# A change to a kernel

A Trainium2 kernel in raw Bass. Each change is traced through the code before it is run; then its result is given, and at the end why.

## The inputs

From the reference program:

~~~python
D_MODEL = 1024
BATCH = 1
SEQ = 256
DEPTH = 1
D_MIX = D_MODEL
ATT_HEADS = 8
ATT_KV_HEADS = 2
ATT_HEAD_DIM = D_MIX // 16
ATT_WIDTH = ATT_HEADS * ATT_HEAD_DIM
ATT_KV_WIDTH = ATT_KV_HEADS * ATT_HEAD_DIM
WINDOW = 128
MLSTM_HEADS = 4
MLSTM_WIDTH = D_MIX - ATT_WIDTH
MLSTM_HEAD_DIM = MLSTM_WIDTH // MLSTM_HEADS
MLSTM_CHUNK = 64
QK_CONV_WIDTH = 4
IN_COLS = ATT_WIDTH + 2 * ATT_KV_WIDTH + 4 * MLSTM_WIDTH + 2 * MLSTM_HEADS
X_HEADS = 4
X_HEAD_DIM = D_MODEL // X_HEADS
MEM_LEN = 256
D_FF = 2816
FFN_CONV_WIDTH = 3
RMS_EPS = 1e-6
NEG_BIG = -1e30
DEPTH_2 = 2
N_MIXERS = 4
LN_EPS = 1e-5
NEG_INF = -1e30
BIG = 1e9
D_FF_2 = -(-8 * D_MODEL // (3 * 256)) * 256
CONV_WIDTH = 31
NSA_HEAD_DIM = 64
NSA_HEADS = D_MODEL // NSA_HEAD_DIM
NSA_KV_GROUPS = 4
NSA_CMP_BLOCK = 32
NSA_CMP_STRIDE = 16
NSA_SLC_BLOCK = 64
NSA_TOP_N = 16
NSA_LOCAL_BLOCKS = 2
NSA_WINDOW = 512
NSA_Q_CHUNK = 32
ROPE_THETA = 500000.0
ROPE_DIMS = NSA_HEAD_DIM // 4
S5_GROUP = 16
S5_STATE = 64
def setup_inputs(seed=0):
    out = dict(first_inputs(seed))
    for name, value in second_inputs(seed + 1).items():
        if name != "x":
            out[name + "_2"] = value
    return out
def setup_inputs(seed=0):
    import zlib
    import numpy as np
    out = dict(_drawn_inputs(seed))
    spreads = {}
    factors = {'norm_mix_g': 5.297,
     'conv_qk_b': 8.0,
     'attn_sinks': 2.783,
     'norm_xattn_g': 8.0,
     'norm_mem_g': 8.0,
     'norm_ffn_g': 3.213,
     'conv_ffn_b': 4.577,
     'norm_mix_2': 3.796,
     'norm_ffn_2': 3.145,
     'conv_b_in_2': 3.833,
     'conv_ln_g_2': 3.6,
     'conv_ln_b_2': 4.326,
     'nsa_q_gain_2': 8.0,
     'nsa_k_gain_2': 8.0,
     'nsa_cmp_pos_2': 35.148,
     'nsa_cmp_b1_2': 27.48}
    for name, (base, spread) in spreads.items():
        noise = np.random.default_rng([zlib.crc32(name.encode()), seed]).standard_normal(out[name].shape)
        drawn = base * np.exp(spread * noise) if base else spread * noise
        out[name] = jnp.asarray(drawn.astype(out[name].dtype))
    for name, factor in factors.items():
        out[name] = (out[name] * factor).astype(out[name].dtype)
    return out
~~~

## The kernel

This version passes the check below. Parts that the changes do not touch are left out, as marked.

~~~python
from contextlib import ExitStack
import numpy as np
import concourse.bass as bass
from concourse import mybir
F32 = mybir.dt.float32
F32R = mybir.dt.float32r
BF16 = mybir.dt.bfloat16
I32 = mybir.dt.int32
ACT = mybir.ActivationFunctionType
ALU = mybir.AluOpType
AX = mybir.AxisListType
P = 128
D = 1024
T = 256
KT = D // P
NT = T // P
HALF = 64
ATT_HEADS, ATT_KV, ATT_DIM = 8, 2, 64
ATT_W = ATT_HEADS * ATT_DIM
WINDOW = 128
ML_HEADS, ML_DIM = 4, 128
ML_W = ML_HEADS * ML_DIM
QK_TAPS = 4
X_HEADS, X_DIM = 4, 256
FF = 2816
# ... lines 26 to 33 stand in the diff
N_CMP = (T - CMP_BLOCK) // CMP_STRIDE + 1
CMP_W = 16
# ... lines 36 to 49 left out
VECS = [
# ... lines 51 to 57 stand in the diff
VEC_AT = {}
VEC_N = 0
for _name, _n in VECS:
# ... lines 61 to 67 stand in the diff
    at, n = {}, 0
# ... lines 69 to 74 left out
WEIGHTS = {
    "w_gates": (KT, GATE_COLS), "w_in": (KT, PAIR), "w_out": (KT, PAIR), "wq_x": (KT, PAIR),
    "wkv_x": (KT, PAIR), "wo_x": (KT, PAIR), "w_up": (KT, PAIR), "w_down": (FT_PART, P),
    "ffn_in_0": (KT, PAIR), "ffn_out_0": (FT_PART, P), "ffn_in_1": (KT, PAIR), "ffn_out_1": (FT_PART, P),
# ... lines 79 to 85 stand in the diff
    + [("w_up", i) for i in range(FT)] + [("w_down", i) for i in range(2 * KT)]
    + [("conv_in", i) for i in range(8)] + [("conv_out", i) for i in range(4)]
# ... lines 88 to 116 left out
def unit_tables():
    at, released, low, halves, dve, pool = {}, [], [], 0, 0, 0
# ... lines 119 to 145 left out
UNIT_AT, UNIT_RELEASED, UNIT_LOW = unit_tables()
# ... lines 147 to 149 left out
SWA_VALUES = [5, 6, 6, 7]
# ... lines 151 to 153 left out
CROSS_VALUES = [3, 5, 3, 5]
# ... lines 155 to 163 left out
def running(counts):
# ... lines 165 to 167 left out
        out.append(total)
# ... lines 169 to 175 stand in the diff
gates_done gate_forget gate_log gate_softplus gate_scanned gate_a gate_turned gate_cols
swa_scored swa_top swa_exp swa_scaled swa_turned swa_pt_act swa_pt_dve swa_valued swa_hi swa_lo
mqk_conv mqk_tanh mqk_done mo_tanh mo_done
ml_exponent ml_qk ml_end ml_exp ml_end_exp ml_score ml_summed ml_abs ml_out ml_hi ml_lo
x_scored x_top x_exp x_scaled x_turned x_pt x_valued x_hi x_lo
# ... lines 181 to 187 stand in the diff
cmp_zero cmp_pos nsa_zero cmp_clear cmp_first cmp_tanh_in cmp_tanh cmp_hidden cmp_second cmp_kept
# ... lines 189 to 191 left out
class Steps:
    def __init__(self, sem):
        self.sem, self.n = sem, 0
    def add(self, instruction):
        self.n += 1
        return instruction.then_inc(self.sem, 1)
def build(nc, dram, out_dram):
    ctx = ExitStack()
    with ctx:
        def sb(name, width, dt=F32, scope=ctx):
            return scope.enter_context(nc.sbuf_tensor(name, [P, width], dt))
        S = {n: ctx.enter_context(nc.semaphore(n)) for n in SIGNALS}
        raw_ring = sb("raw_ring", RAW_SLOTS * UNIT)
        high_ring = sb("high_ring", SPLIT_SLOTS * UNIT, F32R)
        low_ring = sb("low_ring", SPLIT_SLOTS * UNIT, F32R)
        x = sb("x", KT * T)
        squares = sb("squares", KT * T)
# ... lines 209 to 215 stand in the diff
        pos_i = rope_cos[:, :].bitcast(I32)
        norm_diag = sb("norm_diag", NT * P)
        scale_rows = sb("scale_rows", T)[:, :]
        banks = [ctx.enter_context(nc.psum_tensor(f"bank{i}", [P, BANK], F32)) for i in range(8)]
# ... lines 220 to 223 left out
        def vec(name, i=0, n=1):
            return vecs[:, VEC_AT[name] + i:VEC_AT[name] + i + n]
        def const(name):
            table, at = (c32, C32_AT) if name in C32_AT else (c16, C16_AT)
            a, n = at[name]
            return table[:, a:a + n]
# ... lines 230 to 243 left out
        col_a, col_b, col_c, col_d, token_scale = (column(NT) for _ in range(5))
# ... lines 245 to 247 left out
        kv_scope, mix_scope = ExitStack(), ExitStack()
# ... lines 249 to 258 left out
        mqk = sb("mqk", 8 * T, F32, mix_scope)
        mqkt = tiles(mqk, 8)
# ... lines 261 to 267 stand in the diff
        swa_pt = vc[:, 2 * BANK:4 * BANK]
        wide = T + P
        expw, scw = ([gate_rows[:, (2 * i + j) * wide:(2 * i + j + 1) * wide] for i in range(2)] for j in range(2))
# ... lines 271 to 294 left out
        conf_scope = ExitStack()
        U_PAD = CONV_TAPS - 1
        u = sb("u", KT * (U_PAD + T), F32, conf_scope)[:, :].rearrange("p (k t) -> p k t", k=KT)
        conv, conv_th, conv_spare = (sb(n, w, F32, conf_scope)[:, :] for n, w in
# ... lines 299 to 311 stand in the diff
        q, kz, vz = nsa_buf("q", KT * T), nsa_buf("k", 2 * 2 * 2 * T), nsa_buf("v", NT * 2 * 2 * 2 * P)
        nsa_small = nsa_buf("small", SMALL)
        csrc = [nsa_buf("compress0", 3 * T), squares[:, 5 * T:8 * T]]
        o = Operand("nsa_o", KT, nsa_scope)
# ... lines 316 to 322 stand in the diff
        qt = tiles(q)
        kzt = kz.rearrange("p (b g r t) -> p b g r t", b=2, g=2, r=2)
        vzt = vz.rearrange("p (k b r g d) -> p k b r g d", k=NT, b=2, r=2, g=2)
# ... lines 326 to 340 left out
        def unit_view(ring, slot, name):
            kt, cols = WEIGHTS[name]
# ... lines 343 to 358 left out
        def two(p):
            return slice(2 * p, 2 * p + 2)
        def kept(eng, name, n):
            who, value = LINEAR_READ[LINEAR_AT[name, n]]
            eng.wait_ge(S["lin_read_" + who], value)
        def sync_program(sp):
            def load(n):
                name, i = ORDER[n]
                if n >= RAW_SLOTS:
                    by_dve, by_pool = UNIT_LOW[n - RAW_SLOTS]
                    sp.wait_ge(S["weights_lo"], by_dve)
                    if shared_with_pool(n - RAW_SLOTS):
                        sp.wait_ge(S["weights_lo_pool"], by_pool)
                s = n % RAW_SLOTS
                sp.dma_start(unit_view(raw_ring, s, name), dram[name][i]).then_inc(S[f"slot{s}_in"], 16)
            sp.dma_start(vecs[:, :], dram["vecs"]).then_inc(S["vecs_in"], 16)
            load(0)
            for i in range(4):
                cols = slice(2 * i * T, 2 * (i + 1) * T)
                sp.dma_start(x[:, cols], dram["x"][:, cols]).then_inc(S[f"x{i}_in"], 16)
# ... lines 379 to 385 stand in the diff
            sp.dma_start(pos_i, dram["positions"]).then_inc(S["positions_in"], 16)
            for n in range(RAW_SLOTS, len(ORDER)):
                load(n)
            for i in range(4):
                kept(sp, "down2", i)
                cols = slice(2 * i * T, 2 * (i + 1) * T)
                sp.dma_start(out_dram[:, cols], x[:, cols]).then_inc(S["stored"], 16)
            sp.wait_ge(S["stored"], 64)
        def tensor_program(pe):
            waited = set()
            def mm(out, lhs, rhs, start, stop):
                return pe.matmul(out, lhs, rhs, start=start, stop=stop, skip_group_check=True)
# ... lines 398 to 449 left out
            def ones_sums(bank, src, k0, first, stop):
                m = None
                for k in range(2):
                    for t in range(NT):
                        m = mm(bank[:, t:t + 1], src[:, k0 + k, t * P:(t + 1) * P], const("ones")[:, 0:1],
                               first and k == 0 and t == 0, stop and k == 1)
                return m
            def spread(bank, at):
                mm(bank[:, at:at + P], const("ones"), norm_diag[:, 0:P], True, True)
                return mm(bank[:, at + P:at + 2 * P], const("ones"), norm_diag[:, P:2 * P], True, True)
# ... lines 460 to 471 left out
            def swa_scores(n):
                t, g = SWA[n]
                half, keys = slice(g * HALF, (g + 1) * HALF), (t + 1) * P
# ... lines 475 to 523 left out
            def mlstm_scores(hd):
                pick = const("pick")[G, hd * P:(hd + 1) * P]
                ex, qk, em = banks[3], banks[4], banks[5]
                if hd == 0:
                    pe.wait_ge(S["gate_scanned"], 2)
                    pe.wait_ge(S["swa_pt_act"], 4)
                    pe.wait_ge(S["swa_pt_dve"], 2)
# ... lines 531 to 539 stand in the diff
                qt_, kt_ = mqkt[:, hd, :], mqkt[:, 4 + hd, :]
                mm(qk[:, 0:T], kt_[:, 0:P], qt_, True, True)
# ... lines 542 to 548 stand in the diff
                pe.wait_ge(S["ml_score"], hd + 1)
                if hd == 0:
                    kept(pe, "mv1", 1)
# ... lines 552 to 624 left out
            def twice_rows():
                pe.wait_ge(S["twice_diag"], 2)
                spread(banks[3], 0).then_inc(S["twice_spread"], 1)
# ... lines 628 to 662 stand in the diff
                m.then_inc(S["conv_squares_summed"], 1)
                pe.wait_ge(S["conv_root_diag"], 2)
                spread(banks[2], T).then_inc(S["conv_root_spread"], 1)
# ... lines 666 to 668 left out
                unit = UNIT_AT["conv_out", 0]
# ... lines 670 to 681 left out
            def rot_spread(r):
                ex, bank = spares[r % 4], banks[4 + r % 2]
# ... lines 684 to 689 left out
            def rot_turn(r):
# ... lines 691 to 694 left out
                mm(bank[:, :], const("rotate"), raws[r % 4], True, True).then_inc(S["rot_turned"], 1)
            def compress_first(c):
# ... lines 697 to 701 left out
                if c == 1:
                    pe.wait_ge(S["norm_rows"], 6)
                    kept(pe, "nsa_in", 1)
                    pe.wait_ge(S["w1_in"], 16)
                else:
                    pe.wait_ge(S["rot_done"], 1)
                    pe.wait_ge(S["cmp_kept"], 1)
                    pe.wait_ge(S["w1_in"], 32)
                for l in range(CMP_BLOCK):
                    m = mm(view, w[:, l, :], s3[:, :, l:l + span:CMP_STRIDE], l == 0, l == CMP_BLOCK - 1)
# ... lines 712 to 717 stand in the diff
                else:
                    pe.wait_ge(S["cmp_hidden"], 2)
                    m = mm(banks[2][:, T:T + 2 * N_CMP].rearrange("p (g n) -> p g n", g=2), w2[:, 0:P], hid_v[:, :, 0:N_CMP], True, True)
# ... lines 721 to 779 left out
            def nsa_project():
                unit, split = UNIT_AT["nsa_out", 0], [None, None]
# ... lines 782 to 798 left out
            def nsa():
                unit = UNIT_AT["nsa_in", 0]
# ... lines 801 to 849 left out
            for k in range(KT):
                ready(k)
# ... lines 852 to 858 stand in the diff
                m = mm3(lin_bank("ak", 0)[:, 0:T], (hi[:, k, 0:P], lo[:, k, 0:P]), (h.hi[:, k, :], h.lo[:, k, :]),
# ... lines 860 to 889 left out
            unit = UNIT_AT["wkv_x", 0]
# ... lines 891 to 928 left out
        def vector_program(dve):
            step = Steps(S["dve_step"])
            def last_step():
                dve.wait_ge(step.sem, step.n)
            def low(n):
                hi, lo = unit_split(n)
                raw = unit_raw(n)
                for i, ks in enumerate(unit_halves(n)):
                    if i == 1 and shared_with_pool(n):
                        continue
                    dve.wait_ge(S["weights_hi"], 2 * n + i + 1)
                    dve.tensor_tensor(lo[:, ks, :], raw[:, ks, :], hi[:, ks, :], ALU.subtract).then_inc(S["weights_lo"], 1)
# ... lines 941 to 955 left out
            def diagonals(col, sem):
                for t in range(NT):
                    dve.tensor_scalar(norm_diag[:, t * P:(t + 1) * P], const("ident"), col[:, t:t + 1], None,
                                      ALU.mult).then_inc(sem, 1)
# ... lines 960 to 976 left out
            def gate_sums():
# ... lines 978 to 980 left out
                dve.tensor_tensor(gi, banks[7][G, 0:T], scale_rows[G, :], ALU.mult).then_inc(S["gate_forget"], 1)
                dve.wait_ge(S["gate_forget"], 2)
                dve.tensor_scalar(gf, gf, vec("b_f")[G, :], None, ALU.add).then_inc(S["gate_log"], 1)
                step.add(dve.tensor_scalar(gi, gi, vec("b_i")[G, :], None, ALU.add))
                step.add(dve.memset(gneg, 1.0))
            def gate_scans():
# ... lines 987 to 991 left out
                dve.tensor_tensor(ga, gi, gb_, ALU.subtract).then_inc(S["gate_a"], 1)
                dve.wait_ge(S["gate_a"], 1)
                step.add(dve.memset(gz, 0.0))
# ... lines 995 to 1002 stand in the diff
                dve.tensor_copy(a_cols, banks[2][:, 0:NT * ML_HEADS]).then_inc(S["gate_cols"], 1)
            def conv_qk(n):
# ... lines 1005 to 1010 left out
                for i in range(QK_TAPS):
                    for c in range(2):
                        src, w = r[:, c, i:i + T], vec("conv_qk_w", i * KT + 2 * n + c)
                        if i == 0:
                            step.add(dve.tensor_scalar(y[:, c, :], src, w, vec("conv_qk_b", 2 * n + c), ALU.mult, ALU.add))
                        else:
                            dve.wait_ge(step.sem, marks[c])
                            tap = dve.scalar_tensor_tensor(out=y[:, c, :], in0=src, scalar=w, in1=y[:, c, :],
# ... lines 1019 to 1021 left out
                            else:
                                tap.then_inc(S["mqk_conv"], 1)
# ... lines 1024 to 1028 left out
            def out_gate(n):
                dst = mo[:, 2 * n * T:2 * (n + 1) * T]
# ... lines 1031 to 1066 left out
            def swa_low(n):
                t, g = SWA[n]
                rows, ts = slice(g * HALF, (g + 1) * HALF), slice(t * P, (t + 1) * P)
# ... lines 1070 to 1099 left out
                    step.add(dve.tensor_scalar(posf, posf, const("inv_freq"), None, ALU.mult))
# ... lines 1101 to 1205 left out
            def twice_scale():
# ... lines 1207 to 1218 left out
                dve.reciprocal(col_b, col_a).then_inc(S["twice_inverse"], 1)
# ... lines 1220 to 1229 left out
            def rescale_x():
                dve.wait_ge(S["twice_squared"], 4)
                for k in range(KT):
                    dve.scalar_tensor_tensor(out=xt[:, k, :], in0=xt[:, k, :], scalar=vec("norm_final_g", k),
                                             in1=banks[3][:, 0:T], op0=ALU.mult, op1=ALU.mult).then_inc(S["x_rescaled"], 1)
# ... lines 1235 to 1253 stand in the diff
                    if n > 0:
                        dve.wait_ge(S["conv_u"], n)
# ... lines 1256 to 1259 left out
                for c in range(2):
                    k = 2 * i + c
                    dve.wait_ge(S["conv_gate"], k + 1)
                    dve.scalar_tensor_tensor(out=u[:, k, U_PAD:], in0=conv_spare[:, c * T:(c + 1) * T],
# ... lines 1264 to 1276 stand in the diff
                dve.reciprocal(col_b, col_a).then_inc(S["conv_inverse"], 1)
                dve.wait_ge(S["conv_root"], 1)
# ... lines 1279 to 1285 stand in the diff
                    if p >= 1:
                        dve.wait_ge(S["conv_hi"], p)
                        dve.tensor_tensor(conv_act.lo[:, two(p - 1), :], convt[:, two(p - 1), :],
                                          conv_act.hi[:, two(p - 1), :], ALU.subtract).then_inc(S["conv_lo"], 1)
# ... lines 1290 to 1307 stand in the diff
                    add_to_x("conv_out", n)
# ... lines 1309 to 1313 left out
            def rot_scale(r):
                s_a, s_b, s_c = rot_cols[r]
                ex = spares[r % 4]
# ... lines 1317 to 1321 left out
                dve.tensor_copy(ex.rearrange("p (a d) -> p a d", a=8),
                                s_c.unsqueeze(2).broadcast_to([P, 8, HALF])).then_inc(S["rot_spread_in"], 1)
# ... lines 1324 to 1329 left out
            def rot_add(r):
                raw, rot, shape = raws[r % 4], spares[r % 4], [P, 2, T]
# ... lines 1332 to 1340 left out
                if rot_dst[r] is None:
                    dve.wait_ge(S["nsa_zero"], 2)
                    for g in range(2):
                        half = slice(g * HALF, (g + 1) * HALF)
# ... lines 1345 to 1348 left out
            def compress_first(c):
# ... lines 1350 to 1368 left out
                for g in range(2):
                    half, shape = slice(g * HALF, (g + 1) * HALF), [HALF, 2, NSA_R, N_CMP]
# ... lines 1371 to 1416 left out
                    step.add(dve.tensor_tensor(p, p, const("cmp_seen")[:, t * CMP_W:(t + 1) * CMP_W].unsqueeze(1).broadcast_to(
                        [P, heads, CMP_W]), ALU.mult))
# ... lines 1419 to 1435 left out
            def nsa():
                unit = UNIT_AT["nsa_in", 0]
# ... lines 1438 to 1494 left out
            low(0)
            for p in range(KT // 2):
# ... lines 1497 to 1503 stand in the diff
            bank = arrived("ak", 0)
# ... lines 1505 to 1597 left out
        def gpsimd_program(pool):
            step = Steps(S["pool_step"])
            def low_second_half(n):
                hi, lo = unit_split(n)
                raw, ks = unit_raw(n), unit_halves(n)[1]
                pool.wait_ge(S["weights_hi"], 2 * n + 2)
                pool.tensor_tensor(lo[:, ks, :], raw[:, ks, :], hi[:, ks, :], ALU.subtract).then_inc(S["weights_lo_pool"], 1)
            def norm_total(i):
                total = squares[:, 0:2 * T]
                pool.wait_ge(S["norm_squared"], 4 * i + 2)
                pool.tensor_tensor(total, total, squares[:, 2 * T:4 * T], ALU.add).then_inc(S["norm_added"], 1)
# ... lines 1609 to 1632 stand in the diff
                for c in range(2):
                    pool.memset(csrc[c][:, 2 * T:3 * T], 0.0).then_inc(S["cmp_zero"], 1)
                    pool.wait_ge(S["cmp_zero"], c + 1)
                    pool.tensor_copy(csrc[c][:, 2 * T:2 * T + CMP_BLOCK],
                                     vec("cmp_pos", c * CMP_BLOCK, CMP_BLOCK)).then_inc(S["cmp_pos"], 1)
# ... lines 1638 to 1646 left out
            for n in range(12, 20):
# ... lines 1648 to 1659 stand in the diff
            compress_positions()
            norm_total(6)
        def scalar_program(act):
            step = Steps(S["act_step"])
            def last_step():
                act.wait_ge(step.sem, step.n)
            def high(n):
# ... lines 1667 to 1672 left out
                for ks in unit_halves(n):
                    act.activation(hi[:, ks, :], raw[:, ks, :], ACT.Copy).then_inc(S["weights_hi"], 1)
# ... lines 1675 to 1683 left out
            def load_sqrt():
                act.activation(warm, warm, ACT.Sqrt)
# ... lines 1686 to 1705 left out
            def tanh_mo(n):
                dst = mo[:, 2 * n * T:2 * (n + 1) * T]
# ... lines 1708 to 1759 left out
            def cross_exp(n):
# ... lines 1761 to 1765 left out
                for j in range(2):
                    m = act.activation(p[:, j, :], banks[CROSS_SCORES[n]][:, j * T:(j + 1) * T], ACT.Exp, bias=neg[:, j:j + 1],
                                       scale=X_DIM ** -0.5, accum_out=den[:, j:j + 1])
# ... lines 1769 to 1783 left out
            def ffn(f, s, after_add):
                w = ffns[f]
                norm_root(s)
                for n in range(FT):
# ... lines 1788 to 1797 left out
                    else:
                        kept(act, f"up{f}", n)
                        act.activation(w.hidden.hi[:, two(i), :], pairs_of(w.y[b]), ACT.Copy).then_inc(S[f"up{f}_hi"], 1)
# ... lines 1801 to 1813 left out
            def twice_pair(p):
# ... lines 1815 to 1817 left out
                for k in (2 * p, 2 * p + 1):
                    act.activation(h.hi[:, k, :], xt[:, k, :], ACT.Copy, scale=both_gains[:, k:k + 1]).then_inc(S["h_hi"], 1)
# ... lines 1820 to 1835 stand in the diff
                act.wait_ge(S["twice_inverse"], 2)
                act.activation(token_scale, col_b, ACT.Sqrt).then_inc(S["twice_root"], 1)
                for n in range(8):
                    high(unit + n + 3)
                    if n % 2 == 0:
                        kept(act, "conv_in", n)
# ... lines 1842 to 1854 stand in the diff
                    act.wait_ge(S["conv_scaled"], p + 1)
                    for k in (2 * p, 2 * p + 1):
                        act.activation(convt[:, k, :], convt[:, k, :], ACT.Silu, scale=vec("ln_g", k),
                                       bias=vec("ln_b", k)).then_inc(S["conv_silu"], 1)
                    act.wait_ge(S["conv_silu"], 2 * p + 2)
                    act.activation(conv_act.hi[:, two(p), :], convt[:, two(p), :], ACT.Copy).then_inc(S["conv_hi"], 1)
# ... lines 1861 to 1866 left out
            def load_w1(c):
                act.dma_start(w1, dram["cmp_w1"][c]).then_inc(S["w1_in"], 16)
# ... lines 1869 to 1881 left out
            def vsw_tile(v, t):
# ... lines 1883 to 1885 left out
                dst = vzt[:, t, v, :, :, :].rearrange("p r g d -> p r (g d)")
# ... lines 1887 to 1896 left out
            def nsa_exp(n):
# ... lines 1898 to 1907 left out
                for i in range(heads):
                    m = act.activation(p[:, i * keys:(i + 1) * keys], bank[:, i * keys:(i + 1) * keys], ACT.Exp, bias=neg[:, i:i + 1],
                                       scale=NSA_DIM ** -0.5, accum_out=den[:, i:i + 1])
                m.then_inc(S["n_exp"], 1)
            def nsa_turned(n):
# ... lines 1913 to 1916 left out
                act.activation(n_pt[n % 2][:, 0:width], banks[4 + n % 2][:, 0:width], ACT.Copy).then_inc(S["n_pt"], 1)
            def nsa_high(n):
# ... lines 1919 to 1923 left out
                act.activation(o.hi[:, hs, ts], banks[6 + b % 2][:, :].rearrange("p (h q) -> p h q", h=NSA_R),
                               ACT.Copy).then_inc(S["n_hi"], 1)
            def nsa():
# ... lines 1927 to 1932 stand in the diff
                    high(unit + n + 3)
# ... lines 1934 to 2082 left out
def constants():
# ... lines 2084 to 2090 left out
    pick = np.zeros((P, ML_HEADS, P), np.float32)
# ... lines 2092 to 2101 left out
            freq[b + o:b + o + ROPE_HALF, 0] = inv
# ... lines 2103 to 2108 stand in the diff
    distance = np.where((dist >= 0) & (dist < WINDOW), dist, 1e33)
    slopes = 2.0 ** (-8.0 * np.arange(1, ATT_HEADS + 1) / ATT_HEADS)
# ... lines 2111 to 2117 left out
def lay_out(a):
# ... lines 2119 to 2121 left out
    def cols(v, n):
        v = v.reshape(-1, n, P)
        return v.transpose(2, 0, 1).reshape(P, -1)
# ... lines 2125 to 2141 left out
    def both_groups(w):
        out = np.zeros(w.shape[:-2] + (P, P), w.dtype)
# ... lines 2144 to 2149 stand in the diff
    o3 = o2 + 2 * ML_W
# ... lines 2151 to 2166 left out
    w1 = both_groups(a["nsa_cmp_w1_2"][0].reshape(2, CMP_BLOCK, NSA_DIM, NSA_DIM))
    w1 = cont(w1.transpose(0, 2, 1, 3)).reshape(2, P, CMP_BLOCK * P)
    w2 = cont(both_groups(a["nsa_cmp_w2_2"][0]).transpose(1, 0, 2)).reshape(P, 2 * P)
    v = {
        "norm_mix_g": cols(a["norm_mix_g"], KT), "conv_qk_w": cols(a["conv_qk_w"], KT),
        "conv_qk_b": cols(a["conv_qk_b"], KT), "norm_xattn_g": cols(a["norm_xattn_g"], KT),
        "norm_mem_g": cols(a["norm_mem_g"], KT), "norm_ffn_g": cols(a["norm_ffn_g"], KT),
# ... lines 2174 to 2180 stand in the diff
        "cmp_pos": twice(a["nsa_cmp_pos_2"][0].reshape(2 * CMP_BLOCK, NSA_DIM).T),
# ... lines 2182 to 2185 left out
    return {
# ... lines 2187 to 2196 left out
        "conv_in": units(gated(np.concatenate([a["conv_w_in_2"][0][:, D:], a["conv_w_in_2"][0][:, :D]], 1))),
# ... lines 2198 to 2204 stand in the diff
    import concourse.bacc as bacc
# ... lines 2206 to 2208 left out
    dram = {n: nc.dram_tensor("in_" + n, v.shape, mybir.dt.from_np(v.dtype), kind="ExternalInput").ap()
# ... lines 2210 to 2214 left out
~~~

## The check

Each version is built for the chip and then run in the instruction-level simulator with its race detector on. The run must end, and the outputs must be finite and agree with the reference within bounds. A version can fail by a data race, a semaphore race, a deadlock, NaN or inf, wrong values, a read of memory that it has not written, or a refusal by the build. The simulator fills memory that was never written with NaN and refuses most reads of bytes that still belong to an earlier tile. The race detector takes semaphore waits and drains, with what follows from them, as order. Queue order serves between TensorE's matmuls and transposes, except in the row-tile case below; on another engine it does not order a compute instruction's write after an earlier compute instruction's read, whatever the distance. It also counts as data races, when nothing orders them, two engines on one PSUM bank and 32-partition quadrant, reads included; two matmuls from different row tiles of one tiling mode into one bank and quadrant; and two Pool instructions in which different Q7 cores both read or both write the same 16 partitions, the cores being counted from each operand's start partition. A wait on an engine's compute instruction covers its earlier compute instructions. Most reads of SBUF or PSUM bytes last written under another tensor's name are refused, padding included.

## Change 1, to the kernel above

~~~diff
--- before.py
+++ after.py
@@ -26,8 +26,10 @@
 FT = FF // P
 FFN_TAPS = 3
 CONV_TAPS = 31
-CONV_PE_LAST = 20
-CONV_PE, CONV_POOL = 12, 4
+CONV_DELAYS = 12
+CONV_PE = 2 * CONV_DELAYS - 1
+CONV_BLOCKS = D // HALF
+CONV_RING = 5
 NSA_HEADS, NSA_GROUPS, NSA_DIM = 16, 4, 64
 NSA_R = NSA_HEADS // NSA_GROUPS
 CMP_BLOCK, CMP_STRIDE = 32, 16
@@ -51,7 +53,7 @@
     ("norm_mix_g", KT), ("conv_qk_w", QK_TAPS * KT), ("conv_qk_b", KT), ("norm_xattn_g", KT),
     ("norm_mem_g", KT), ("norm_ffn_g", KT), ("conv_ffn_w", FFN_TAPS * FT), ("conv_ffn_b", FT),
     ("norm_final_g", KT), ("norm_mix_2", 2 * KT), ("norm_ffn_2", 2 * KT), ("conv_b_in", 2 * KT),
-    ("conv_w_dw", CONV_TAPS * KT), ("conv_b_dw", KT), ("ln_g", KT), ("ln_b", KT),
+    ("conv_w_dw", (CONV_TAPS - CONV_PE) * KT), ("conv_b_dw", KT), ("ln_g", KT), ("ln_b", KT),
     ("q_gain", 1), ("k_gain", 3), ("cmp_b1", 2), ("cmp_pos", 2 * CMP_BLOCK), ("b_i", 1), ("b_f", 1),
     ("sinks", ATT_HEADS),
 ]
@@ -61,7 +63,7 @@
     VEC_AT[_name] = VEC_N
     VEC_N += _n
 C32 = [("ident", P), ("ones", P), ("half_cols", 2), ("rotate", P), ("pick", ML_HEADS * P),
-       ("cmp_seen", NT * CMP_W), ("inv_freq", 1), ("head_rows", NSA_R)]
+       ("cmp_seen", NT * CMP_W), ("inv_freq", 1), ("head_rows", NSA_R), ("ones_d", P), ("fold", HALF)]
 C16 = [("ident16", P), ("distance", 2 * P), ("slopes", ATT_HEADS * P), ("causal", P),
        ("causal_t", P), ("cmp_mask", NT * CMP_W)]
 def columns(table):
@@ -79,7 +81,7 @@
     "conv_in": (KT, PAIR), "conv_out": (KT, PAIR), "nsa_in": (KT, PAIR), "nsa_gates": (KT, 3 * NSA_HEADS),
     "nsa_out": (KT, PAIR),
 }
-POOL_SHARE = ("w_in", "wkv_x", "conv_in")
+POOL_SHARE = ("w_in", "wkv_x")
 ORDER = (
     [("w_gates", 0)] + [("w_in", i) for i in range(11)] + [("wkv_x", i) for i in range(8)]
     + [("w_out", i) for i in range(4)] + [("wq_x", i) for i in range(4)] + [("wo_x", i) for i in range(4)]
@@ -169,7 +171,7 @@
     return out
 SWA_BANKS = running([1, 1, 2, 2])
 SIGNALS = """
-vecs_in consts_in positions_in mem_in x0_in x1_in x2_in x3_in slot0_in slot1_in slot2_in slot3_in w1_in stored
+vecs_in consts_in positions_in mem_in x0_in x1_in x2_in x3_in slot0_in slot1_in slot2_in slot3_in w1_in w2_in toep_in stored
 weights_hi weights_lo weights_lo_pool half_done lin_done lin_read_dve lin_read_act
 dve_step act_step pool_step warm_set
 h_hi h_lo norm_squared norm_added norm_summed norm_inverse norm_root norm_diag norm_spread norm_rows x_rescaled
@@ -181,7 +183,7 @@
 rope_angle rope_done
 up0_pre up0_silu up0_hi up0_lo up1_silu up1_hi up1_lo up2_silu up2_hi up2_lo
 twice_gain twice_squared twice_summed twice_inverse twice_root twice_diag twice_spread twice_rows
-conv_gate conv_u conv_diag conv_pe conv_pool conv_out_of conv_done conv_sums conv_mean_diag conv_mean
+conv_gate conv_u conv_phases conv_toep conv_pe conv_done conv_mean
 conv_centred conv_squared conv_squares_summed conv_inverse conv_root conv_root_diag conv_root_spread
 conv_scaled conv_silu conv_hi conv_lo
 rot_squared rot_summed rot_inverse rot_root rot_spread_in rot_spread rot_normed rot_turned rot_sin rot_done
@@ -209,7 +211,6 @@
         vecs = sb("vecs", VEC_N)
         c32 = sb("c32", C32_N)
         c16 = sb("c16", C16_N, BF16)
-        w2 = sb("w2", 2 * P)
         small = sb("small", SMALL)
         rope_cos = sb("rope_cos", T)
         rope_sin = sb("rope_sin", T)
@@ -261,7 +262,7 @@
         mv = sb("mv", NT * ML_W, F32, mix_scope)
         mo = sb("mo", 4 * T, F32, mix_scope)
         gate_rows = sb("gate_rows", 7 * T, F32, mix_scope)
-        gm2 = sb("gm2", 2 * T, F32, mix_scope)
+        gm_end = sb("gm_end", T, F32, mix_scope)
         G = slice(0, ML_HEADS)
         gi, gf, gb_, ga, gmx, gz, gneg = (gate_rows[G, i * T:(i + 1) * T] for i in range(7))
         swa_p = [kc[:, 0:2 * BANK], kc[:, 2 * BANK:4 * BANK], vc[:, 0:2 * BANK]]
@@ -299,13 +300,10 @@
                                      (("conv", KT * T), ("conv_th", 2 * T), ("conv_spare", 2 * T)))
         convt = tiles(conv)
         conv_act = Operand("conv_act", KT, conf_scope)
-        diag_ring = [sb(f"conv_diag{i}", CONV_PE_LAST * P, F32, conf_scope) for i in range(2)]
-        pool_tap = sb("conv_pool_tap", T, F32, conf_scope)[:, :]
-        pool_acc = [sb(f"conv_pool{i}", T, F32, conf_scope)[:, :] for i in range(2)]
+        phases = sb("conv_phases", CONV_BLOCKS * (T + U_PAD) // 2, F32, conf_scope)[:, :].rearrange("p (b t) -> p b t", b=CONV_BLOCKS)
+        toep_cols = sb("conv_toep_cols", CONV_BLOCKS * 2 * CONV_DELAYS, F32, conf_scope)
+        toep_ring = [sb(f"conv_toep{i}", CONV_DELAYS * P, F32, conf_scope) for i in range(CONV_RING)]
         conf_scope.close()
-        def pe_taps(k):
-            return CONV_PE if k < KT - 2 else CONV_PE_LAST
-        TAPS_BEFORE = [sum(pe_taps(j) for j in range(k)) for k in range(KT + 1)]
         nsa_scope = ExitStack()
         def nsa_buf(name, width):
             return sb("nsa_" + name, width, F32, nsa_scope)[:, :]
@@ -316,7 +314,7 @@
         work = nsa_buf("work", 16 * T)
         raws, spares = ([work[:, (2 * i + j) * 2 * T:(2 * i + j + 1) * 2 * T] for i in range(4)] for j in range(2))
         hid, kcmp = nsa_buf("hid", 2 * 16), nsa_buf("kcmp", 2 * 2 * CMP_W)
-        w1 = nsa_buf("w1", CMP_BLOCK * P)
+        w1, w2 = nsa_buf("w1", CMP_BLOCK * P), nsa_buf("w2", 2 * P)
         n_p = [w1[:, i * BANK:(i + 1) * BANK] for i in range(3)]
         n_pt = [w1[:, i * BANK:(i + 1) * BANK] for i in range(3, 5)]
         vcmp, hid_wide = squares[:, 0:4 * T], squares[:, 4 * T:5 * T]
@@ -379,7 +377,6 @@
             load(1)
             sp.dma_start(c32[:, :], dram["c32"]).then_inc(S["consts_in"], 16)
             sp.dma_start(c16[:, :], dram["c16"]).then_inc(S["consts_in"], 16)
-            sp.dma_start(w2[:, :], dram["cmp_w2"]).then_inc(S["consts_in"], 16)
             load(2)
             load(3)
             sp.dma_start(mem, dram["mem"]).then_inc(S["mem_in"], 16)
@@ -531,9 +528,9 @@
                     pe.wait_ge(S["mqk_done"], 4)
                 else:
                     pe.wait_ge(S["ml_exp"], 2 * hd)
-                mm(ex[:, 0:T], pick, gm2[G, 0:T], True, False)
+                mm(ex[:, 0:T], pick, rope_sin[G, 0:T], True, False)
                 mm(ex[:, 0:P], const("ident16"), const("causal_t"), False, True)
-                mm(ex[:, T:wide], pick, gm2[G, P:T], False, False)
+                mm(ex[:, T:wide], pick, rope_sin[G, P:T], False, False)
                 mm(ex[:, T:wide], const("ident16"), const("causal_t"), False, True).then_inc(S["ml_exponent"], 1)
                 if hd > 0:
                     pe.wait_ge(S["ml_score"], hd)
@@ -542,7 +539,7 @@
                 mm(qk[:, T:wide], kt_[:, P:T], qt_[:, P:T], True, True).then_inc(S["ml_qk"], 1)
                 if hd > 0:
                     pe.wait_ge(S["ml_end_exp"], hd)
-                mm(em[:, 0:T], pick, gm2[G, T:2 * T], True, True).then_inc(S["ml_end"], 1)
+                mm(em[:, 0:T], pick, gm_end[G, :], True, True).then_inc(S["ml_end"], 1)
             def mlstm_sums(hd):
                 b = hd % 2
                 num, den = banks[6], banks[7]
@@ -628,35 +625,36 @@
                 pe.wait_ge(S["twice_diag"], 4)
                 spread(banks[2], T).then_inc(S["twice_spread"], 1)
             def convolve(k):
-                bank, ring = banks[5 + k % 3], diag_ring[k % 2]
-                n_pe = pe_taps(k)
-                pe.wait_ge(S["conv_u"], k + 2 - k % 2)
+                bank = banks[5 + k % 3]
+                pe.wait_ge(S["conv_phases"], k + 1)
                 if k >= 3:
-                    pe.wait_ge(S["conv_out_of"], k - 2)
-                for i in range(n_pe):
-                    pe.wait_ge(S["conv_diag"], TAPS_BEFORE[k] + i + 1)
-                    m = mm(bank[:, 0:T], ring[:, i * P:(i + 1) * P], u[:, k, i:i + T], i == 0, i == n_pe - 1)
-                m.then_inc(S["conv_pe"], 1)
-            def conv_sums(p):
-                pe.wait_ge(S["conv_done"], 2 * p + 2)
-                m = ones_sums(banks[4], convt, 2 * p, p == 0, p == KT // 2 - 1)
-                if p == KT // 2 - 1:
-                    m.then_inc(S["conv_sums"], 1)
+                    pe.wait_ge(S["conv_done"], k - 2)
+                for half in range(2):
+                    b = 2 * k + half
+                    toep, out = toep_ring[b % CONV_RING], bank[:, half * P:(half + 1) * P]
+                    pe.wait_ge(S["conv_toep"], b + 1)
+                    for d in range(CONV_DELAYS):
+                        m = mm(out, toep[:, d * P:(d + 1) * P], phases[:, b, d:d + P], d == 0, d == CONV_DELAYS - 1)
+                    m.then_inc(S["conv_pe"], 1)
+            def conv_mean(k):
+                pe.wait_ge(S["conv_done"], k + 1)
+                m = mm(banks[4][:, 0:T], const("ones_d"), convt[:, k, :], k == 0, k == KT - 1)
+                if k == KT - 1:
+                    m.then_inc(S["conv_mean"], 1)
             def conformer():
                 unit = UNIT_AT["conv_in", 0]
                 for n in range(8):
                     pair("conv_in", n, unit + n, h, h_ready(4) if n == 0 else None,
                          twice_sums if n == 0 else None, twice_rows if n == 0 else None)
-                    if n >= 5 and n % 2 == 1:
-                        conv_sums((n - 5) // 2)
+                    if n >= 3:
+                        conv_mean(n - 3)
                     if n >= 2:
                         convolve(n - 2)
                 convolve(6)
-                conv_sums(2)
+                conv_mean(5)
                 convolve(7)
-                conv_sums(3)
-                pe.wait_ge(S["conv_mean_diag"], 2)
-                spread(banks[3], 0).then_inc(S["conv_mean"], 1)
+                conv_mean(6)
+                conv_mean(7)
                 for p in range(KT // 2):
                     pe.wait_ge(S["conv_squared"], p + 1)
                     m = ones_sums(banks[2], tiles(squares), 2 * p, p == 0, p == KT // 2 - 1)
@@ -712,6 +710,7 @@
                 m.then_inc(S["cmp_first"], 1)
             def compress_second(c):
                 if c == 1:
+                    pe.wait_ge(S["w2_in"], 16)
                     pe.wait_ge(S["cmp_hidden"], 1)
                     for pr in range(2):
                         m = mm(banks[2][:, T + pr * P:T + (pr + 1) * P], hid_wide[:, pr * P:(pr + 1) * P], w2[:, P:2 * P], True, True)
@@ -852,7 +851,7 @@
                 m = mm3(banks[7][0:GATE_COLS, 0:T], (hi[:, k, :], lo[:, k, :]), (h.hi[:, k, :], h.lo[:, k, :]),
                         k == 0, k == KT - 1)
             m.then_inc(S["gates_done"], 1)
-            pe.wait_ge(S["consts_in"], 48)
+            pe.wait_ge(S["consts_in"], 32)
             norm_sums(0)()
             hi, lo = weights(1)
             for k in range(KT):
@@ -995,8 +994,8 @@
                 last_step()
                 step.add(dve.tensor_tensor_scan(gmx, ga, gz, 0.0, ALU.max, ALU.max))
                 last_step()
-                dve.tensor_scalar(gm2[G, 0:T], gmx, -1.0, None, ALU.mult).then_inc(S["gate_scanned"], 1)
-                dve.scalar_tensor_tensor(out=gm2[G, T:2 * T], in0=gb_, scalar=-1.0, in1=gmx, op0=ALU.mult,
+                dve.tensor_scalar(rope_sin[G, 0:T], gmx, -1.0, None, ALU.mult).then_inc(S["gate_scanned"], 1)
+                dve.scalar_tensor_tensor(out=gm_end[G, :], in0=gb_, scalar=-1.0, in1=gmx, op0=ALU.mult,
                                          op1=ALU.subtract).then_inc(S["gate_scanned"], 1)
             def gate_columns():
                 dve.wait_ge(S["gate_turned"], 1)
@@ -1235,19 +1234,23 @@
             def conv_taps(k):
                 acc = convt[:, k, :]
                 dve.wait_ge(S["conv_u"], k + 2 - k % 2)
-                for tap in range(pe_taps(k) + CONV_POOL, CONV_TAPS):
-                    w, src = vec("conv_w_dw", tap * KT + k), u[:, k, tap:tap + T]
-                    if tap == pe_taps(k) + CONV_POOL:
+                for tap in range(CONV_PE, CONV_TAPS):
+                    w, src = vec("conv_w_dw", (tap - CONV_PE) * KT + k), u[:, k, tap:tap + T]
+                    if tap == CONV_PE:
                         step.add(dve.tensor_scalar(acc, src, w, vec("conv_b_dw", k), ALU.mult, ALU.add))
                     else:
                         last_step()
                         step.add(dve.scalar_tensor_tensor(out=acc, in0=src, scalar=w, in1=acc, op0=ALU.mult, op1=ALU.add))
-                last_step()
-                dve.wait_ge(S["conv_pe"], k + 1)
-                dve.tensor_tensor(acc, acc, banks[5 + k % 3][:, 0:T], ALU.add).then_inc(S["conv_out_of"], 1)
-                dve.wait_ge(S["conv_out_of"], k + 1)
-                dve.wait_ge(S["conv_pool"], k + 1)
-                dve.tensor_tensor(acc, acc, pool_acc[k % 2], ALU.add).then_inc(S["conv_done"], 1)
+            def conv_add(k):
+                last_step()
+                dve.wait_ge(S["conv_pe"], 2 * k + 2)
+                for half in range(2):
+                    rows = slice(half * HALF, (half + 1) * HALF)
+                    for phase in range(2):
+                        src = banks[5 + k % 3][phase * HALF:(phase + 1) * HALF, half * P:(half + 1) * P]
+                        dst = convt[rows, k, phase:T:2]
+                        m = dve.tensor_tensor(dst, src, dst, ALU.add)
+                m.then_inc(S["conv_done"], 1)
             def conv_in(n):
                 i = n // 2
                 if n % 2 == 0:
@@ -1264,13 +1267,10 @@
                                              scalar=vec("conv_b_in", k), in1=conv_th[:, c * T:(c + 1) * T],
                                              op0=ALU.add, op1=ALU.mult).then_inc(S["conv_u"], 1)
             def conv_norm():
-                dve.wait_ge(S["conv_sums"], 1)
-                step.add(dve.tensor_scalar(col_a, banks[4][:, 0:NT], 1.0 / D, None, ALU.mult))
-                last_step()
-                diagonals(col_a, S["conv_mean_diag"])
+                mean_pair = banks[4][:, 0:T].unsqueeze(1).broadcast_to([P, 2, T])
                 dve.wait_ge(S["conv_mean"], 1)
-                for k in range(KT):
-                    dve.tensor_tensor(convt[:, k, :], convt[:, k, :], banks[3][:, 0:T], ALU.subtract).then_inc(S["conv_centred"], 1)
+                for p in range(KT // 2):
+                    dve.tensor_tensor(convt[:, two(p), :], convt[:, two(p), :], mean_pair, ALU.subtract).then_inc(S["conv_centred"], 1)
                 dve.wait_ge(S["conv_squares_summed"], 1)
                 step.add(dve.tensor_scalar(col_a, banks[2][:, 0:NT], 1.0 / D, LN_EPS, ALU.mult, ALU.add))
                 last_step()
@@ -1279,7 +1279,7 @@
                 diagonals(col_c, S["conv_root_diag"])
                 root_pair = banks[2][:, T:2 * T].unsqueeze(1).broadcast_to([P, 2, T])
                 dve.wait_ge(S["conv_root_spread"], 1)
-                dve.wait_ge(S["conv_centred"], KT)
+                dve.wait_ge(S["conv_centred"], KT // 2)
                 for p in range(KT // 2 + 1):
                     if p < KT // 2:
                         dve.tensor_tensor(convt[:, two(p), :], convt[:, two(p), :], root_pair, ALU.mult).then_inc(S["conv_scaled"], 1)
@@ -1290,18 +1290,22 @@
             def conformer():
                 unit = UNIT_AT["conv_in", 0]
                 step.add(dve.memset(u[:, :, 0:U_PAD], 0.0))
+                step.add(dve.memset(phases[:, :, 0:U_PAD // 2], 0.0))
                 for n in range(8):
                     if n == 0:
                         twice_scale()
                         twice_rows()
                     conv_in(n)
+                    low(unit + n + 3)
                     if n >= 2:
                         conv_taps(n - 2)
-                    low(unit + n + 3)
+                        conv_add(n - 2)
                     if n == 0:
                         rescale_x()
                 conv_taps(6)
+                conv_add(6)
                 conv_taps(7)
+                conv_add(7)
                 conv_norm()
                 dve.wait_ge(S["x_rescaled"], KT)
                 for n in range(4):
@@ -1497,7 +1501,7 @@
                 norm_low(0, xt, gain_of("norm_mix_g"), p)
             low(1)
             low(2)
-            dve.wait_ge(S["consts_in"], 48)
+            dve.wait_ge(S["consts_in"], 32)
             norm_scale(0)
             low(3)
             norm_rows(0)
@@ -1609,24 +1613,17 @@
                 pool.wait_ge(S["norm_squared"], 4 * i + 3)
                 pool.wait_ge(S["norm_added"], 2 * i + 1)
                 pool.tensor_tensor(total, total, squares[:, 4 * T:6 * T], ALU.add).then_inc(S["norm_added"], 1)
-            def conv_taps(k):
-                n_pe, acc = pe_taps(k), pool_acc[k % 2]
-                pool.wait_ge(S["conv_u"], k + 2 - k % 2)
-                if k >= 2:
-                    pool.wait_ge(S["conv_done"], k - 1)
-                for i, tap in enumerate(range(n_pe, n_pe + CONV_POOL)):
-                    w, src = vec("conv_w_dw", tap * KT + k), u[:, k, tap:tap + T]
-                    if i == 0:
-                        step.add(pool.tensor_scalar(acc, src, w, None, ALU.mult))
-                        continue
-                    pool.wait_ge(step.sem, step.n)
-                    step.add(pool.tensor_scalar(pool_tap, src, w, None, ALU.mult))
-                    pool.wait_ge(step.sem, step.n)
-                    added = pool.tensor_tensor(acc, acc, pool_tap, ALU.add)
-                    if i < CONV_POOL - 1:
-                        step.add(added)
-                    else:
-                        added.then_inc(S["conv_pool"], 1)
+            def conv_toeplitz(b):
+                if b == 0:
+                    kept(pool, "down0", 3)
+                    pool.wait_ge(S["toep_in"], 16)
+                if b >= CONV_RING:
+                    pool.wait_ge(S["conv_pe"], b - CONV_RING + 1)
+                n = 2 * CONV_DELAYS
+                shape = [P, n, HALF]
+                pool.tensor_tensor(toep_ring[b % CONV_RING][:, :].rearrange("p (d c) -> p d c", d=n),
+                                   const("fold").unsqueeze(1).broadcast_to(shape),
+                                   toep_cols[:, b * n:(b + 1) * n].unsqueeze(2).broadcast_to(shape), ALU.mult).then_inc(S["conv_toep"], 1)
             def compress_positions():
                 pool.wait_ge(S["norm_summed"], 6)
                 pool.memset(hid_wide, 0.0).then_inc(S["cmp_clear"], 1)
@@ -1648,12 +1645,8 @@
                 low_second_half(n)
             norm_total(2)
             norm_total(3)
-            for n in range(8):
-                low_second_half(UNIT_AT["conv_in", n])
-                if n >= 5:
-                    conv_taps(n - 5)
-            for k in range(3, KT):
-                conv_taps(k)
+            for b in range(CONV_BLOCKS):
+                conv_toeplitz(b)
             norm_total(4)
             norm_total(5)
             nsa_zeros()
@@ -1820,16 +1813,17 @@
                 act.activation(tiles(squares)[:, two(p), :], xt[:, two(p), :], ACT.Square).then_inc(S["twice_squared"], 1)
                 if p == KT // 2 - 1:
                     load_sqrt()
-            def conv_diagonals(k):
-                ring = diag_ring[k % 2]
-                if k >= 2:
-                    act.wait_ge(S["conv_pe"], k - 1)
-                for i in range(pe_taps(k)):
-                    act.activation(ring[:, i * P:(i + 1) * P], const("ident"), ACT.Copy,
-                                   scale=vec("conv_w_dw", i * KT + k)).then_inc(S["conv_diag"], 1)
+            def conv_phases(k):
+                for half in range(2):
+                    rows = slice(half * HALF, (half + 1) * HALF)
+                    act.wait_ge(S["conv_u"], k + 1)
+                    for phase in range(2):
+                        m = act.activation(phases[phase * HALF:(phase + 1) * HALF, 2 * k + half, U_PAD // 2:],
+                                           u[rows, k, U_PAD + phase:U_PAD + T:2], ACT.Copy)
+                m.then_inc(S["conv_phases"], 1)
             def conformer():
                 unit = UNIT_AT["conv_in", 0]
-                conv_diagonals(0)
+                act.dma_start(toep_cols[:, :], dram["conv_toep"]).then_inc(S["toep_in"], 16)
                 high(unit + 2)
                 act.wait_ge(S["twice_inverse"], 1)
                 act.activation(col_c, col_b, ACT.Sqrt).then_inc(S["twice_root"], 1)
@@ -1842,13 +1836,13 @@
                         for c in range(2):
                             g = conv_th[:, c * T:(c + 1) * T]
                             act.activation(g, g, ACT.Sigmoid, bias=vec("conv_b_in", KT + n + c)).then_inc(S["conv_gate"], 1)
-                    if n >= 2:
-                        conv_diagonals(n - 1)
-                conv_diagonals(7)
+                    if n % 2 == 1:
+                        conv_phases(n - 1)
+                        conv_phases(n)
+                load_sqrt()
                 for p in range(KT // 2):
-                    act.wait_ge(S["conv_centred"], 2 * p + 2)
+                    act.wait_ge(S["conv_centred"], p + 1)
                     act.activation(tiles(squares)[:, two(p), :], convt[:, two(p), :], ACT.Square).then_inc(S["conv_squared"], 1)
-                load_sqrt()
                 act.wait_ge(S["conv_inverse"], 1)
                 act.activation(col_c, col_b, ACT.Sqrt).then_inc(S["conv_root"], 1)
                 for p in range(KT // 2):
@@ -1927,6 +1921,7 @@
                 unit = UNIT_AT["nsa_in", 0]
                 act.wait_ge(S["h_lo"], 7 * KT)
                 load_w1(1)
+                act.dma_start(w2, dram["cmp_w2"]).then_inc(S["w2_in"], 16)
                 high(unit + 2)
                 norm_root(5)
                 for n in range(8):
@@ -2103,6 +2098,7 @@
     f = {"ident": np.eye(P), "ones": np.ones((P, P)),
          "half_cols": np.stack([i < HALF, i >= HALF], 1), "rotate": rotate,
          "pick": pick.reshape(P, -1), "cmp_seen": seen.reshape(P, -1), "inv_freq": freq,
+         "ones_d": np.full((P, P), 1.0 / D), "fold": i[:, None] % HALF == np.arange(HALF)[None, :],
          "head_rows": i[:, None] // CMP_W % NSA_R == np.arange(NSA_R)[None, :]}
     c32 = np.concatenate([f[n].astype(np.float32) for n, _ in C32], 1)
     dist = i[:, None] + WINDOW - np.arange(2 * P)[None, :]
@@ -2144,6 +2140,15 @@
         out[..., 0:HALF, 0:HALF] = w
         out[..., HALF:P, HALF:P] = w
         return out
+    def toeplitz(w):
+        out = np.zeros((2, HALF, CONV_BLOCKS, CONV_DELAYS, 2), w.dtype)
+        for d in range(CONV_DELAYS):
+            for phase in range(2):
+                for to in range(2):
+                    tap = 2 * d + phase - to
+                    if 0 <= tap < CONV_PE:
+                        out[phase, :, :, d, to] = w[tap].reshape(CONV_BLOCKS, HALF).T
+        return out.reshape(P, -1)
     w_in = a["w_in"][0]
     o1 = ATT_W + ATT_KV * ATT_DIM
     o2 = o1 + ATT_KV * ATT_DIM
@@ -2174,7 +2179,7 @@
         "conv_ffn_w": cols(a["conv_ffn_w"], FT), "conv_ffn_b": cols(a["conv_ffn_b"], FT),
         "norm_final_g": cols(a["norm_final_g"], KT), "norm_mix_2": cols(a["norm_mix_2"], KT),
         "norm_ffn_2": cols(a["norm_ffn_2"], KT), "conv_b_in": cols(a["conv_b_in_2"], KT),
-        "conv_w_dw": cols(a["conv_w_dw_2"], KT), "conv_b_dw": cols(a["conv_b_dw_2"], KT),
+        "conv_w_dw": cols(a["conv_w_dw_2"][..., CONV_PE:, :], KT), "conv_b_dw": cols(a["conv_b_dw_2"], KT),
         "ln_g": cols(a["conv_ln_g_2"], KT), "ln_b": cols(a["conv_ln_b_2"], KT),
         "q_gain": twice(a["nsa_q_gain_2"][0])[:, None], "k_gain": twice(a["nsa_k_gain_2"][0].T),
         "cmp_b1": twice(a["nsa_cmp_b1_2"][0].T),
@@ -2198,7 +2203,7 @@
         "conv_out": units(a["conv_w_out_2"][0]),
         "nsa_in": units(nsa_in),
         "nsa_gates": units(nsa[:, qd + 6 * 256:], 3 * NSA_HEADS),
-        "cmp_w1": w1,
+        "cmp_w1": w1, "conv_toep": toeplitz(a["conv_w_dw_2"].reshape(CONV_TAPS, D)),
         "nsa_out": units(a["nsa_w_out_2"][0][nsa_order]),
     }
 def kernel(**inputs):
~~~

### Trace

1. Inventory, in diff order.
- Constants: `CONV_DELAYS`=12, `CONV_PE`=23, `CONV_BLOCKS`=16, `CONV_RING`=5.
- `conv_w_dw` shrinks to 8·KT columns. `ones_d` and `fold` join c32.
- `conv_in` leaves `POOL_SHARE`. Signals change: `w2_in`, `toep_in`, `conv_phases` and `conv_toep` are new.
- `w2` moves to the NSA scope. `gm2` splits into `rope_sin` rows and `gm_end`.
- `diag_ring`, `pool_tap` and `pool_acc` go. `phases`, `toep_cols` and `toep_ring` come.
- SP drops the w2 load, so `consts_in` is awaited at 32.
- PE: Toeplitz `convolve` in banks 5-7, `conv_mean` in bank 4, a `w2_in` wait.
- DVE: 8 taps, `conv_add`, paired centring, a memset of `phases`, `low` moved earlier.
- Pool: `conv_toeplitz`. ACT: `conv_phases`, two DMAs, `load_sqrt` moved.
- Host: `toeplitz` and the sliced weights.

2. Toeplitz algebra. Column m of `phases` holds u[2m+phase]. The product for output parity `to` at column j reads u[2(j+d)+phase]. The wanted index is 2j+to+tap, so tap = 2d+phase-to, as the host writes. Tap 0 with to=1 comes from d=0, phase=1. Tap 22 comes from d=11, phase 0 for to=0, and d=11, phase 1 for to=1. Tap 23 is excluded by `tap < CONV_PE`, and DVE starts at 23. No tap is lost or doubled.

3. Layouts. Host order is (phase, c, block, d, to), reshaped to [128, 384], and `toep_cols` is 16·24=384. Pool writes group d·2+to of 64 columns with `fold` picking c = p % 64, so `toep[:, d*P:(d+1)*P]` is (to, c), the PSUM partition order. `phases` has 286/2=143 columns per block. Moving slice d=11 ends at 139. ACT writes columns 15..142 from u[30+phase::2], 128 values. All shapes agree.

4. Is anything in `phases` unwritten? Columns 0..14 come from the DVE memset. PE waits `conv_phases`, ACT waited `conv_u`, and the DVE instruction behind `conv_u` follows the memset. That chain covers the pad. ACT's last of four copies carries the increment, covering the other three.

5. `conv_add(k)`: PSUM rows phase·64, columns half·128, go to `convt[rows, k, phase:T:2]`. For half=1, phase=0 the PSUM input starts at partition 0 and SBUF at 64. Only one tensor input is in SBUF and one in PSUM, so the Trainium skill's VectorE hang on two SBUF inputs in different quadrants does not apply. Both phases and halves tile all 256 tokens of 128 channels. `last_step()` orders it after the taps.

6. PSUM. Half 1 opens with start=True in the same bank as half 0. Does that damage half 0? The Trainium skill's PSUM page says `first_mm` clears bits, not data, and half 0 is already finished. DVE reads at `conv_pe` ≥ 2k+2, after both. Convolve(3) reuses bank 5 after `conv_done` ≥ 1, convolve(7) bank 6 after ≥ 5, so no bank conflict there.
Bank 4 holds an open mean group from n=3 to the end. Convolve uses 5..7, the root work bank 2. The bank of `pair("conv_in", n)` is left out; the old code held bank 4 open over n=5 and n=7, with conv_in pairs between. `conv_mean(0)` follows `conv_done` 1 on DVE and `conv_phases` 1 on ACT, which cover older readers.

7. Toeplitz ring. b=5 waits `conv_pe` ≥ 1, meaning block 0 is consumed; b=15 waits ≥ 11, block 10, also slot 0. PE waits `conv_toep` ≥ b+1. First write: `kept(pool, "down0", 3)` places it after ffn0's last product and its reader. `toep_in` reaches 16 before the columns are read. Pool reads `fold` after that DVE point, itself after `consts_in` 32. A broadcast two-input SBUF multiply is an ordinary Pool instruction, and every operand starts at partition 0.

8. Does the cycle PE, ACT, DVE close?
- ACT n=1: high(unit+4), then phases(0), (1) need `conv_u` 2, from DVE `conv_in(1)`, which needs PE pair 1.
- PE n=2: pair 2, then convolve(0) needs phases 1, already available.
- DVE n=2: `low(unit+5)` needs ACT high(unit+5), which at most needs a pair that PE runs before convolve(0), if the split ring has three slots; then `conv_add(0)`.
- PE n=3: `conv_mean(0)` needs `conv_done` 1.
- PE n=4: convolve(2) needs phases 3, from ACT n=3 and DVE `conv_in(3)`; DVE gets there after `conv_add(0)`.
- Tail: convolve(6) needs phases 7 (ACT n=7); `conv_mean(5)` needs `conv_add(5)` at DVE n=7; `conv_mean(6)` and (7) follow `conv_add(6)` and (7).
No cycle appears. The ring size is left out.

9. Weight splitting. With `conv_in` unshared, `low` no longer skips i=1, Pool's calls are gone, and SP's Pool wait is conditional on the same predicate. Pool's remaining `range(12, 20)` is the eight `wkv_x` units. The table body is left out but is keyed on `POOL_SHARE`.

10. Normalisation. `ones_d` is 1/1024, exact, so bank 4 is the mean on every partition. DVE waits `conv_mean`, after PE's last read of `convt`. Centring increments four times; ACT waits p+1, DVE waits KT//2=4. The next in-place scaling waits `conv_root_spread`, behind ACT's squares. The removed `conv_mean_diag` wait only served the mean's use of `norm_diag` and bank 3, now gone. The second `load_sqrt` on `warm` follows ACT's wait on `conv_u` 8, which follows `conv_gate`, so ACT's earlier write of `warm` is ordered.

11. `w2`. ACT issues its DMA after `h_lo` 7·KT. PE waits `w2_in` 16 in the c==1 branch; `compress_first(1)` uses w1 load 16 and c=0 load 32, so c==1 is first. `n_p` and `n_pt` are slices of `w1` only, ending at 5·512=2560 of 4096.

12. `rope_sin[G]` as scratch. DVE writes it before the first `gate_scanned`; PE reads rows 0..3, matching `pick`. Could rope generation write it between? Its printed line stands after `swa_low`, but the call order and `posf` are left out. Undecided, not a found fault.

13. Space. The conformer scope trades 20480+1024+2048=23552 bytes for 9152+1536+30720=41408, growth of 17856. It becomes about 79 KiB against an NSA scope of similar size. The global part shrinks by 1024+736-768=992 bytes. The full total cannot be formed from the printed lines.

14. `a["conv_w_dw_2"][..., CONV_PE:, :]` is right if the tap axis is next to last. The array's shape is not printed; `reshape(CONV_TAPS, D)` fits that.

15. Weighing. No printed line yields a race, cycle or wrong index. The residual risks are `rope_sin` timing, SBUF space and the weight shape. The riskiest new access is PE's read of `phases`, closed by `pe.wait_ge(S["conv_phases"], k + 1)` with ACT's `conv_u` wait behind it. The forecast is a pass.

Verdict before the run: it passes the check (chance of passing: 77 in 100).

### Result

The version passed the check. It also gave the right result on a Trainium2 chip.

## Why change 1 passed

A near version failed with a data race:

~~~text
PsumBankConflict: PSUM bank conflict (core 0): DVE READ(bank5) and the earlier PE WRITE(bank5) both use PSUM bank 5, partitions 0-31, and nothing orders them: the earlier instruction is PE instruction #3520 and engine DVE is only synchronized with PE instructions through #3508.
Prior Instruction I-4258 :  PE Matmult out=[dt.float32@bank5_set+128:[[512, 128], [1, 128]]] in=[dt.float32@conv_phases_set+154:[[2288, 128], [1, 128]], dt.float32@conv_toep1_set+1408:[[1536, 128], [1, 128]]] start_tensor_calc=False stop_tensor_calc=True tile_size=(128, 128) tile_position=(0, 0)  update:S[conv_pe]++1
[cut]
~~~

From that version to this one:

~~~diff
--- before.py
+++ after.py
@@ -1244,7 +1244,7 @@
             def conv_add(k):
                 last_step()
+                dve.wait_ge(S["conv_pe"], 2 * k + 2)
                 for half in range(2):
                     rows = slice(half * HALF, (half + 1) * HALF)
-                    dve.wait_ge(S["conv_pe"], 2 * k + half + 1)
                     for phase in range(2):
                         src = banks[5 + k % 3][phase * HALF:(phase + 1) * HALF, half * P:(half + 1) * P]
~~~

The easiest place to break is the PSUM bank that both halves of a channel tile share. `convolve(k)` writes `bank[:, half * P:(half + 1) * P]` for both halves of `banks[5 + k % 3]`. Each half's last matmul increments `conv_pe`, so half 0 ends at 2k+1 and half 1 at 2k+2. `conv_add(k)` holds every read of that bank behind `dve.wait_ge(S["conv_pe"], 2 * k + 2)`.

The near version waited `2 * k + half + 1` inside the half loop. For k=0, half 0 could then be read at value 1 while PE was still writing columns 128 to 255.

The message names the PE side of this pair. `bank5_set+128` is half 1. `conv_phases_set+154` is 143+11, so block 1, delay 11, and `conv_toep1_set+1408` is 11·128. DVE was synchronized only through #3508, exactly 12 matmuls before #3520, which is the end of block 0. The DVE read is named only by bank; half 0 of `conv_add(0)` is the likely one.

The deciding rule is in the message and in the Trainium skill's PSUM page: two engines collide per bank and 32-partition quadrant, even on disjoint columns. By that page, collisions on a chip raise an error and mostly corrupt reads. The near version on a chip was not run.

The trace in hindsight. The forecast was right. Step 6 decided it: "DVE reads at `conv_pe` ≥ 2k+2, after both" is the ordering whose loss the near version shows. Step 15 ranked PE's read of `phases` as the riskiest access instead, although the bank wait was already found.

Step 13 is false in "about 79 KiB": with the two halves of `conv_act` at 8192 bytes each, the scope is 37824+41408=79232 bytes, about 77.4 KiB. Its growth of 17856 bytes and its global shrinkage of 992 bytes recount correctly.

The pass settles the doubts left open on `rope_sin` timing (step 12), space (step 13) and the tap axis (step 14). Steps 6 (the bank of the `conv_in` pairs), 7 (who reads `down0`), 8 (split ring size) and 9 (table body) rested partly on left-out lines.

To carry over. When one PSUM bank is filled in several column parts and another engine reads it, check that the first read waits for the last matmul into that bank and those quadrants, or that the later matmuls wait for the read, because a count per column part alone leaves the bank shared.
